# A change to a kernel

A Trainium2 kernel in Tile for eight cores. Each change is traced through the code before it is run; then its result is given, and at the end why.

## The inputs

From the reference program:

~~~python
D_MODEL = 2048
BATCH = 1
SEQ = 512
DEPTH = 1
HEAD_DIM = 64
N_HEADS_A = 16
N_HEADS_B = 16
N_KV_B = 2
REP_B = N_HEADS_B // N_KV_B
D_A = N_HEADS_A * HEAD_DIM
D_B = N_HEADS_B * HEAD_DIM
D_KV_B = N_KV_B * HEAD_DIM
D_MIX = D_A + D_B
IN_COLS = 3 * D_A + D_B + 2 * D_KV_B
N_ALIBI = N_HEADS_A + N_HEADS_B
DILATED_CFG = ((128, 1), (512, 4), (2048, 16))
SWA_WINDOW = 128
BLK = 128
D_FF = -(-(8 * D_MODEL) // (3 * 256)) * 256
EPS = 1e-6
kernel_name = "hybrid_dilated_swa_sink_alibi"
_drawn_inputs = setup_float32
def setup_float32(seed: int = 0) -> dict:
    key = jax.random.key(0)
    ks = jax.random.split(key, 12)
    f32 = jnp.float32
    x = jax.random.normal(ks[0], (BATCH, SEQ, D_MODEL), f32)
    attn_norm = 1.0 + 0.05 * jax.random.normal(ks[1], (DEPTH, D_MODEL), f32)
    w_in = jax.random.normal(ks[2], (DEPTH, D_MODEL, IN_COLS), f32) * D_MODEL ** -0.5
    sinks = 0.5 * jax.random.normal(ks[3], (DEPTH, N_HEADS_B), f32)
    out_norm_a = 1.0 + 0.05 * jax.random.normal(ks[4], (DEPTH, D_A), f32)
    out_norm_b = 1.0 + 0.05 * jax.random.normal(ks[5], (DEPTH, D_B), f32)
    w_out = jax.random.normal(ks[6], (DEPTH, D_MIX, D_MODEL), f32) * D_MIX ** -0.5
    ffn_norm = 1.0 + 0.05 * jax.random.normal(ks[7], (DEPTH, D_MODEL), f32)
    w_gate = jax.random.normal(ks[8], (DEPTH, D_MODEL, D_FF), f32) * D_MODEL ** -0.5
    w_up = jax.random.normal(ks[9], (DEPTH, D_MODEL, D_FF), f32) * D_MODEL ** -0.5
    w_down = jax.random.normal(ks[10], (DEPTH, D_FF, D_MODEL), f32) * D_FF ** -0.5
    final_norm = 1.0 + 0.05 * jax.random.normal(ks[11], (D_MODEL,), f32)
    return {"x": x, "attn_norm": attn_norm, "w_in": w_in, "sinks": sinks,
            "out_norm_a": out_norm_a, "out_norm_b": out_norm_b, "w_out": w_out,
            "ffn_norm": ffn_norm, "w_gate": w_gate, "w_up": w_up, "w_down": w_down,
            "final_norm": final_norm}
def setup_float32(seed=0):
    import zlib
    import numpy as np
    out = dict(_drawn_inputs(seed))
    spreads = {}
    factors = {}
    for name, (base, spread) in spreads.items():
        noise = np.random.default_rng([zlib.crc32(name.encode()), seed]).standard_normal(out[name].shape)
        drawn = base * np.exp(spread * noise) if base else spread * noise
        out[name] = __import__('jax').numpy.asarray(drawn.astype(out[name].dtype))
    for name, factor in factors.items():
        out[name] = (out[name] * factor).astype(out[name].dtype)
    return out
def setup_inputs():
    return {k: jnp.asarray(v).astype(jnp.bfloat16) for k, v in setup_float32(0).items()}
~~~

## The kernel

This version passes the check below. Parts that the changes do not touch are left out, as marked.

~~~python
import contextlib
import numpy as np
from concourse import mybir
import concourse.bass as bass
from concourse.masks import make_identity
ALL = ("core_a", "core_b", "hbm")
BF = mybir.dt.bfloat16
F32 = mybir.dt.float32
ACT = mybir.ActivationFunctionType
ALU = mybir.AluOpType
AX = mybir.AxisListType
ET = mybir.EngineType
# ... lines 13 to 15 left out
def input_shard_spec():
    return {
        "sinks": (None, ALL),
        "out_norm_a": (None, ALL),
        "out_norm_b": (None, ALL),
        "w_out": (None, None, ALL),
        "ffn_norm": (None, ALL),
        "w_gate": (None, None, ALL),
        "w_up": (None, None, ALL),
# ... lines 25 to 27 left out
def tables():
# ... lines 29 to 31 left out
    mult = ((dist <= 128).astype(np.float64) + (dist % 4 == 0) + (dist % 16 == 0)) * (dist >= 0)
    lnm = np.where(mult > 0, np.log(np.maximum(mult, 1e-9)), NEG).astype(np.float32)
# ... lines 34 to 36 left out
    sl = np.stack([[-sa[2 * c], -sa[2 * c + 1], -sb[2 * c], -sb[2 * c + 1]] for c in range(8)])
    return lnm, np.broadcast_to(sl[:, None, :], (8, 128, 4)).astype(np.float32).copy()
# ... lines 39 to 50 left out
def kernel(tc, ins, outs):
    nc = tc.nc
    G = [list(range(8))]
    x = ins["x"][0]
    w_in = ins["w_in"][0]
# ... lines 56 to 59 left out
    def after(later, earlier):
        tc.add_manual_dep(later.ins, earlier.ins.name,
                          mybir.DependencyInfo(mybir.DependencyClass.Sync, mybir.DependencyReason.DATA), reason="order")
    with contextlib.ExitStack() as st:
        st.enter_context(tc.manual_schedule(engines={ET.PE, ET.DVE, ET.Activation, ET.Pool, ET.SP}))
        pool = st.enter_context(tc.sbuf_pool(name="sb", bufs=1))
        rot = st.enter_context(tc.sbuf_pool(name="rot", bufs=3))
# ... lines 67 to 72 stand in the diff
        def bank(tag, shape, dt=F32):
            return psum.tile(shape, dt, tag=tag, name=tag, bufs=nbufs[tag])
        GX = pool.tile([128, 4, 8, 260], BF, name="GX")
        G2 = pool.tile([128, 4, 8, 258], BF, name="G2")
        AC = pool.tile([128, 2, 5, 8, 256], BF, name="AC")
# ... lines 78 to 86 stand in the diff
            tc.collective(replica_groups=G, shared_outs=[t[:] for t in (GX, G2, AC, AR)], sems=24)
        )
        sems = list(cc.sems)
        def bcast(dst, src, pattern, sizes=None):
            sem = sems.pop(0)
            inc = cc.remote_dma_broadcast_einops(dst.bitcast(F32), src.bitcast(F32), remote_sem=sem, repeat=pattern,
                                                 sizes=sizes)
            trig = cc.last_trigger
# ... lines 95 to 126 stand in the diff
        nc.sync.dma_start(out=snk[:], in_=ins["sinks"][:, :].to_broadcast([128, 2]))
        ld_wa(3)
        for kc in range(2):
            nc.sync.dma_start(out=wkv[:, 8 * kc:8 * kc + 8, :], in_=wv[:, 8 * kc:8 * kc + 8, 4096:4352])
# ... lines 131 to 143 stand in the diff
        def load_up_block(b, p, gate, names=("w_gate", "w_up")):
            lo, hi = 256 * b, min(704, 256 * b + 256)
            for n in names:
                w = p.tile([128, 16, hi - lo], BF, name=f"{n}{b}", bufs=1)
                wgu[n, b] = w
                for q in range(2):
                    d = nc.sync.dma_start(out=w[:, 8 * q:8 * q + 8, :],
                                          in_=ins[n][0].rearrange("(k p) c -> p k c", p=128)[:, 8 * q:8 * q + 8, lo:hi])
                    if gate is not None:
                        after(d, gate)
        warm = pool.tile([128, 512], BF, name="warm")
        nc.vector.memset(warm[:], 0.5)
        idb = pool.tile([128, 128], BF, name="idb")
        make_identity(nc, idb[:])
        idf = pool.tile([128, 128], F32, name="idf")
        make_identity(nc, idf[:])
        onf = pool.tile([128, 128], F32, name="onf")
        nc.vector.memset(onf[:], 1.0)
        onb = pool.tile([128, 1], BF, name="onb")
# ... lines 163 to 169 stand in the diff
            w = int(np.prod(dst.shape[1:]))
            nc.gpsimd.tensor_scalar(out=dst, in0=src, scalar1=1.0 / n, scalar2=EPS, op0=ALU.mult, op1=ALU.add)
            nc.gpsimd.tensor_tensor(out=dst, in0=dst, in1=mhalf[:, 0:w], op=ALU.pow)
        def bc_rows(dst, rstd, n):
            ps = bank("S", [128, 128 * n])
            for t in range(n):
                dg = rot.tile([128, 128], F32, name="dg")
                nc.vector.tensor_scalar(out=dg[:], in0=idf[:], scalar1=rstd[:, t:t + 1], scalar2=None, op0=ALU.mult)
                nc.tensor.matmul(ps[:, t * 128:(t + 1) * 128], onf[:], dg[:], start=True, stop=True)
            nc.scalar.copy(out=dst, in_=ps[:])
        nc.gpsimd.iota(dist, pattern=[[-1, 512]], base=384, channel_multiplier=1,
                       allow_small_or_imprecise_dtypes=True)
        mA = [attn.tile([128, 512], F32, name=f"mA{h}") for h in range(2)]
        mB = [attn.tile([128, 256], F32, name=f"mB{h}") for h in range(2)]
        nsk = pool.tile([128, 2], F32, name="nsk")
        LB0 = [attn.tile([128, 129], F32, name=f"LBz{h}") for h in range(2)]
        LB = [[attn.tile([128, 257], F32, name=f"LB{h}{i}") for i in range(2)] for h in range(2)]
        def biases():
            nc.vector.tensor_scalar(out=nsk[:], in0=snk[:], scalar1=-1.0, scalar2=None, op0=ALU.mult)
            for h in range(2):
                nc.vector.tensor_copy(out=LB0[h][:, 128:129], in_=nsk[:, h:h + 1])
                for i in range(2):
                    nc.vector.tensor_copy(out=LB[h][i][:, 256:257], in_=nsk[:, h:h + 1])
                nc.vector.scalar_tensor_tensor(out=mA[h][:], in0=dist, scalar=slc[:, h:h + 1], in1=lnm,
                                               op0=ALU.mult, op1=ALU.add)
                nc.gpsimd.tensor_scalar(out=mB[h][:], in0=dist[:, 256:512], scalar1=slc[:, 2 + h:3 + h], scalar2=None,
                                        op0=ALU.mult)
                nc.gpsimd.affine_select(out=mB[h][:], in_=mB[h][:], compare_op=ALU.is_ge, fill=NEG, base=128,
                                        pattern=[[-1, 256]], channel_multiplier=1)
                nc.gpsimd.affine_select(out=mB[h][:], in_=mB[h][:], compare_op=ALU.is_ge, fill=NEG, base=-1,
                                        pattern=[[1, 256]], channel_multiplier=-1)
        ssq = pool.tile([128, 4, 4], F32, name="ssq")
        rstd1 = pool.tile([128, 4], F32, name="rstd1")
        r1bc = attn.tile([128, 512], F32, name="r1bc")
        qT, kT, vA = [attn.tile([128, 512], BF, name=n) for n in ("qTa", "kTa", "vA")]
        qTb, kTb = [attn.tile([128, 512], BF, name=n) for n in ("qTb", "kTb")]
        vB = attn.tile([128, 256], BF, name="vB")
        acc = {}
        def x_tr(t, kh):
# ... lines 209 to 223 stand in the diff
            if n == 1:
                rstd_from(rstd1[:, ts], ssq[:, ts, 0], D)
            else:
                nc.vector.reduce_sum(out=rstd1[:, ts], in_=ssq[:, ts, 0:n], axis=AX.X)
                rstd_from(rstd1[:, ts], rstd1[:, ts], D)
        def qkv_a(kc, hf):
# ... lines 230 to 236 stand in the diff
                    nc.tensor.matmul(qk[:, 0, :], wA[0][:, k, :], r, start=k == 0, stop=k == 15, skip_group_check=True)
                    nc.tensor.matmul(qk[:, 1, :], wA[1][:, k, :], r, start=False, stop=k == 15, skip_group_check=True)
                    for t in range(2):
                        nc.tensor.matmul(v[:, t, :], xT[:, k, 256 * hf + t * 128:256 * hf + (t + 1) * 128],
                                         wA[2][:, k, :], start=(k == 0 and t == 0), stop=k == 15,
                                         skip_group_check=True)
                if kc == 3:
                    hs = slice(256 * hf, 256 * hf + 256)
                    nc.vector.scalar_tensor_tensor(out=qT[:, hs], in0=qk[:, 0, :], scalar=0.125, in1=r1bc[:, hs],
                                                   op0=ALU.mult, op1=ALU.mult)
                    nc.vector.tensor_tensor(out=kT[:, hs], in0=qk[:, 1, :], in1=r1bc[:, hs], op=ALU.mult)
                    for t in range(2):
                        nc.scalar.mul(vA[:, 256 * hf + t * 128:256 * hf + (t + 1) * 128], v[:, t, :],
                                      rstd1[:, 2 * hf + t:2 * hf + t + 1])
            return f
        wg = acf[:, 12288:14336].rearrange("p (k i c) -> p k i c", k=16, i=2)
        vTb = acf[:, 14336:14848]
        def kv_prep(kc):
# ... lines 255 to 292 stand in the diff
                    k0 = 0 if is_a else max(0, t - 1)
                    nb = t + 1 - k0
                    nk = nb * 128
                    nm = rot.tile([128, 2], F32, name="nm", bufs=4)
                    ss = rot.tile([128, 2], F32, name="ss", bufs=4)
                    sps, Ls, Ps = [], [], []
                    for h in range(2):
                        hp = slice(64 * h, 64 * h + 64)
                        sp = bank("S", [128, 512])
                        nc.tensor.matmul(sp[:, 0:nk], q[hp, t * 128:(t + 1) * 128], k[hp, k0 * 128:k0 * 128 + nk],
                                         start=True, stop=True)
# ... lines 304 to 310 stand in the diff
                            bias, init, ne = mB[h][:, 256 - nk:256], nsk[:, h:h + 1], nk + 1
                        nc.vector.tensor_tensor_reduce(out=L[:, 0:nk], in0=sps[h][:, 0:nk], in1=bias, scale=-1.0,
                                                       scalar=init, op0=ALU.add, op1=ALU.min,
                                                       accum_out=nm[:, h:h + 1])
                        P = attn.tile([128, 513], BF, name="P", bufs=4)
                        nc.scalar.activation(out=P[:, 0:ne], in_=L[:, 0:ne], func=ACT.Exp, bias=nm[:, h:h + 1],
                                             scale=-1.0, accum_out=ss[:, h:h + 1])
                        Ps.append(P)
                    st8[t] = (k0, nb, nk, Ps, ss)
                return f
            def s1b(t):
                def f():
                    k0, nb, nk, Ps, ss = st8[t]
                    nc.vector.reciprocal(out=ss[:], in_=ss[:])
                    Pns = []
                    for h in range(2):
                        Pn = attn.tile([128, 512], BF, name="Pn", bufs=4)
                        nc.vector.tensor_scalar(out=Pn[:, 0:nk], in0=Ps[h][:, 0:nk], scalar1=ss[:, h:h + 1],
                                                scalar2=None, op0=ALU.mult)
                        Pns.append(Pn)
                    st8[t] = (k0, nb, nk, Pns)
                return f
            def s2(t):
                def f():
                    k0, nb, nk, Ps = st8[t]
                    pt = bank("PT", [128, 2, nk], BF)
                    for h in range(2):
                        for b in range(nb):
                            nc.tensor.transpose(pt[:, h, b * 128:(b + 1) * 128], Ps[h][:, b * 128:(b + 1) * 128], idb[:])
                    pts = attn.tile([128, 2, 512], BF, name="pts", bufs=2)
                    nc.vector.tensor_copy(out=pts[:, 0, 0:nk], in_=pt[:, 0, :])
                    nc.scalar.copy(out=pts[:, 1, 0:nk], in_=pt[:, 1, :])
                    st8[t] = (k0, nb, pts)
                return f
            def s3(t):
                def f():
                    k0, nb, pts = st8[t]
                    if t % 2 == 0:
                        st8["sq"] = attn.tile([128, 256], BF, name="sq", bufs=2)
                        st8["sd"] = attn.tile([128, 2, 130], BF, name="sd", bufs=4)
                    sq, sd = st8["sq"], st8["sd"]
                    po = bank("po", [128, 128])
                    for h in range(2):
                        hp = slice(64 * h, 64 * h + 64)
                        for b in range(nb):
                            kb = k0 + b
                            vv = (v[:, kb * 128 + 64 * h:kb * 128 + 64 * h + 64] if is_a
                                  else v[:, kb * 64:kb * 64 + 64])
                            nc.tensor.matmul(po[hp, :], vv, pts[:, h, b * 128:(b + 1) * 128], start=b == 0,
                                             stop=b == nb - 1)
                    i = t % 2
                    nc.scalar.activation(out=sq[:, 128 * i:128 * i + 128], in_=po[:], func=ACT.Square)
                    nc.vector.tensor_scalar(out=sd[:, i, 0:128], in0=po[:], scalar1=gc[:, gcol:gcol + 1], scalar2=None,
                                            op0=ALU.mult)
                return f
            def s4():
                sq, sd = st8["sq"], st8["sd"]
                pq = bank("po", [128, 2])
                for i in range(2):
                    nc.tensor.matmul(pq[:, i:i + 1], sq[:, 128 * i:128 * i + 128], onb[:], start=True, stop=True)
                nc.scalar.copy(out=sd[:, :, 128:130].bitcast(F32).rearrange("p t o -> p (t o)"), in_=pq[:])
                gw = GX[:, go + hf, :, :]
                trig[is_a, hf] = bcast(gw, sd[:].rearrange("p t f -> p (t f)"), "R p f -> S p R f")
            return {"s1": s1, "s1b": s1b, "s2": s2, "s3": s3, "s4": s4}
        x1 = pool.tile([128, 4, 256], F32, name="x1")
        rab = pool.tile([128, 2, 4], F32, name="rab")
        def w_out(hf):
            st8 = {}
            def part(t, i):
                def f():
                    if t % 2 == 0:
                        st8[i] = bank("mm", [128, 2, 256])
                    for r in range(8):
                        o = 130 * (t % 2)
                        nc.tensor.matmul(st8[i][:, t % 2, :], GX[:, 2 * i + hf, r, o:o + 128], wo[:, 8 * i + r, :], start=r == 0,
                                         stop=r == 7)
                return f
            def stats(i):
                def f():
                    for t in (2 * hf, 2 * hf + 1):
                        o = 130 * (t % 2) + 128
                        nc.vector.reduce_sum(out=rab[:, i, t:t + 1],
                                             in_=GX[:, 2 * i + hf, :, o:o + 2].bitcast(F32).rearrange("p r o -> p (r o)"), axis=AX.X)
                    ts = slice(2 * hf, 2 * hf + 2)
                    rstd_from(rab[:, i, ts], rab[:, i, ts], 1024)
                return f
            def fin_a(t):
                def f():
                    nc.vector.scalar_tensor_tensor(out=x1[:, t, :], in0=st8[0][:, t % 2, :], scalar=rab[:, 0, t:t + 1],
                                                   in1=xo[:, t, :], op0=ALU.mult, op1=ALU.add)
                return f
            def finx(t):
                def f():
                    x1b = rot.tile([128, 256], BF, name="x1b", bufs=2)
                    nc.vector.scalar_tensor_tensor(out=x1b[:], in0=st8[1][:, t % 2, :], scalar=rab[:, 1, t:t + 1],
                                                   in1=x1[:, t, :], op0=ALU.mult, op1=ALU.add)
                    st8["x", t] = x1b
                return f
            def fint(t):
# ... lines 410 to 440 stand in the diff
            for t in (2 * hf, 2 * hf + 1):
                nc.vector.reduce_sum(out=rstd2[:, t:t + 1],
                                     in_=G2[:, t, :, 256:258].bitcast(F32).rearrange("p r o -> p (r o)"), axis=AX.X)
# ... lines 444 to 450 stand in the diff
            def mm(i, k0):
# ... lines 452 to 458 stand in the diff
                                         start=k == 0, stop=k == 15)
                return f
# ... lines 461 to 475 stand in the diff
                    g, u = gs[0:64, 0, :], gs[0:64, 1, :]
                nc.scalar.activation(out=sl[0:n], in_=g, func=ACT.Silu)
                nc.vector.tensor_tensor(out=ac[0:n], in0=sl[0:n], in1=u, op=ALU.mult)
                if j < 5:
                    bcast(AC[:, hf, j, :, :], ac[:], "R p f -> S p R f")
                else:
                    bcast(AR[:, hf, :, :], ac[0:64], "R (a b) f -> S (R a) b f", {"a": 16, "b": 4})
            ps = [mm(0, 0), mm(0, 8)] + ([mm(1, 0), mm(1, 8)] if j < 5 else [])
            last = ps.pop()
            return ps + [lambda: (last(), fin())]
        s3 = pool.tile([128, 4, 258], BF, name="s3")
        rf = pool.tile([128, 4], F32, name="rf")
        def down(t, lp, wd):
            pd = bank("mm", [128, 256])
            ts = slice((t % 2) * 128, (t % 2) * 128 + 128)
            for j in range(5):
                for r in range(8):
                    nc.tensor.matmul(pd[:], AC[:, t // 2, j, r, ts], wd[:, j, r, :], start=(j == 0 and r == 0), stop=False)
            for b in range(4):
# ... lines 495 to 501 stand in the diff
        def finish(t, lp):
            nc.vector.reduce_sum(out=rf[:, t:t + 1],
                                 in_=X2[:, t, :, 256:258].bitcast(F32).rearrange("p r o -> p (r o)"),
                                 axis=AX.X)
            rstd_from(rf[:, t:t + 1], rf[:, t:t + 1], D)
            ot = lp.tile([128, 8, 256], BF, name="ot")
            nc.vector.tensor_scalar(out=ot[:], in0=X2[:, t, :, 0:256], scalar1=rf[:, t:t + 1],
                                    scalar2=None, op0=ALU.mult)
            nc.sync.dma_start(out=out[t * 128:(t + 1) * 128, :], in_=ot[:].rearrange("p r c -> p (r c)"))
        def dummy(n):
            def f():
                ps = bank("po", [128, 512])
                for _ in range(n):
                    nc.tensor.matmul(ps[:], warm[:, 0:128], warm[:], start=True, stop=True)
# ... lines 516 to 651 stand in the diff
            if t > 0:
                finish(t - 1, lp)
        finish(3, lp)
~~~

## The check

Each version is built for the chip and then run in the instruction-level simulator with its race detector on. The run must end, and the outputs must be finite and agree with the reference within bounds. A version can fail by a data race, a semaphore race, a deadlock, NaN or inf, wrong values, a read of memory that it has not written, or a refusal by the build. The simulator fills memory that was never written with NaN and refuses most reads of bytes that still belong to an earlier tile. Tile gives a tile its slot at its first write; tiles of one tag take their slots in the order in which the code first writes them, while other ready work may be reordered; a deadlock over slots is found when the kernel is built.

## Change 1, to the kernel above

~~~diff
--- before.py
+++ after.py
@@ -67,6 +67,7 @@
         attn_cm = tc.sbuf_pool(name="attn", bufs=1, side="right")
         attn = attn_cm.__enter__()
         psum = st.enter_context(tc.psum_pool(name="ps", bufs=1))
+        upl = st.enter_context(tc.sbuf_pool(name="upl", bufs=2))
         early_cm = tc.sbuf_pool(name="early", bufs=1)
         early = early_cm.__enter__()
         nbufs = {"mm": 3, "S": 2, "PT": 2, "po": 1}
@@ -78,9 +79,10 @@
         AR = pool.tile([128, 2, 4, 256], BF, name="AR")
         wd = pool.tile([128, 6, 8, 256], BF, name="wd")
         wdf = wd[:].rearrange("p j r f -> p (j r f)")
-        xs = wdf[:, 0:8192].rearrange("p (t d) -> p t d", t=4)
-        wkv = wdf[:, 8192:12288].rearrange("p (k c) -> p k c", k=16)
-        xT = AC[:].rearrange("p h j r f -> p (h j r f)")[:, 0:8192].rearrange("p (k s) -> p k s", k=16)
+        acf = AC[:].rearrange("p h j r f -> p (h j r f)")
+        xT = wdf[:, 0:8192].rearrange("p (k s) -> p k s", k=16)
+        xs = [wdf[:, 8192:10240], wdf[:, 10240:12288], acf[:, 0:2048], acf[:, 2048:4096]]
+        wkv = acf[:, 4096:8192].rearrange("p (k c) -> p k c", k=16)
         g2f = G2[:].rearrange("p t r f -> p (t r f)")
         X2 = GX[:].rearrange("p i r f -> p (i r f)")[:, 0:8256].rearrange("p (t r f) -> p t r f", t=4, r=8)
         cc = st.enter_context(
@@ -95,32 +97,31 @@
             cc.wait_inc(sem, inc, acquire=[dst])
             return trig
         xv = x.rearrange("(t p) d -> p t d", p=128)
-        wA = [g2f[:, 2048 * i:2048 * i + 2048].rearrange("p (k c) -> p k c", k=16) for i in range(3)]
-        acf = AC[:].rearrange("p h j r f -> p (h j r f)")
+        wA = [g2f[:, 4128 + 2048 * i:4128 + 2048 * i + 2048].rearrange("p (k c) -> p k c", k=16) for i in range(2)]
+        wA.append(acf[:, 16896:18944].rearrange("p (k c) -> p k c", k=16))
         wA.append(acf[:, 10240:12288].rearrange("p (k c) -> p k c", k=16))
         wv = w_in.rearrange("(k p) c -> p k c", p=128)
-        gains = early.tile([20, 128], BF, name="gains")
+        gains = early.tile([16, 128], BF, name="gains")
+        gain2 = early.tile([4, 128], BF, name="gain2")
         aux = AR[:].rearrange("p h b f -> p (h b f)").bitcast(F32)
         lnm, dist = aux[:, 0:512], aux[:, 512:1024]
         slc = pool.tile([128, 4], F32, name="slc")
         snk = pool.tile([128, 2], BF, name="snk")
         def ld_x(t):
-            nc.sync.dma_start(out=xs[:, t, :], in_=xv[:, t, :])
+            nc.sync.dma_start(out=xs[t], in_=xv[:, t, :])
         def ld_wa(kc):
             for i in range(3):
                 nc.sync.dma_start(out=wA[i][:, 4 * kc:4 * kc + 4, :],
                                   in_=wv[:, 4 * kc:4 * kc + 4, bass.ds(pid * 128 + 1024 * i, 128)])
         nc.scalar.dma_start(out=gains[0:16, :], in_=ins["attn_norm"][0].rearrange("(k p) -> k p", p=128))
-        nc.scalar.dma_start(out=gains[16:17, :], in_=ins["out_norm_a"][:, :])
-        nc.scalar.dma_start(out=gains[17:18, :], in_=ins["out_norm_b"][:, :])
-        nc.scalar.dma_start(out=gains[18:20, :], in_=ins["ffn_norm"][0].rearrange("(k p) -> k p", p=128))
+        nc.scalar.dma_start(out=gain2[0:1, :], in_=ins["out_norm_a"][:, :])
+        nc.scalar.dma_start(out=gain2[1:2, :], in_=ins["out_norm_b"][:, :])
+        nc.scalar.dma_start(out=gain2[2:4, :], in_=ins["ffn_norm"][0].rearrange("(k p) -> k p", p=128))
         ld_x(0)
         ld_x(1)
         pid = nc.sync.partition_id()
         ld_wa(0)
-        ld_x(2)
         ld_wa(1)
-        ld_x(3)
         ld_wa(2)
         nc.sync.dma_start(out=lnm, in_=lnm_d[:, :])
         nc.sync.dma_start(out=slc[:], in_=sl_d[bass.ds(pid, 1), :, :].rearrange("o p f -> (o p) f"))
@@ -131,13 +132,16 @@
         for kc in range(2):
             nc.sync.dma_start(out=wA[3][:, 8 * kc:8 * kc + 8, :],
                               in_=wv[:, 8 * kc:8 * kc + 8, bass.ds(pid * 128 + 3072, 128)])
+        ld_x(2)
+        ld_x(3)
         wo = pool.tile([128, 16, 256], BF, name="wo")
         xo = pool.tile([128, 4, 256], BF, name="xo")
         gf = pool.tile([128, 256], BF, name="gf")
-        def ld_wo():
+        def ld_wo(gate):
             for q in range(2):
-                nc.sync.dma_start(out=wo[:, 8 * q:8 * q + 8, :],
-                                  in_=ins["w_out"][0].rearrange("(k p) c -> p k c", p=128)[:, 8 * q:8 * q + 8, :])
+                d = nc.sync.dma_start(out=wo[:, 8 * q:8 * q + 8, :],
+                                      in_=ins["w_out"][0].rearrange("(k p) c -> p k c", p=128)[:, 8 * q:8 * q + 8, :])
+                after(d, gate)
             nc.sync.dma_start(out=xo[:], in_=xv[:, :, bass.ds(pid * 256, 256)])
             nc.sync.dma_start(out=gf[:], in_=ins["final_norm"][:].rearrange("(o c) -> o c", o=1).to_broadcast([128, 256]))
         wgu = {}
@@ -163,7 +167,7 @@
         nc.vector.memset(onb[:], 1.0)
         mhalf = pool.tile([128, 4], F32, name="mhalf")
         nc.vector.memset(mhalf[:], -0.5)
-        gc = pool.tile([128, 20], F32, name="gc")
+        gc = pool.tile([128, 4], F32, name="gc")
         gcb = pool.tile([128, 16], BF, name="gcb")
         mhs = pool.tile([128, 1], F32, name="mhs")
         def rstd_from(dst, src, n):
@@ -209,15 +213,15 @@
             def f():
                 tp = bank("PT", [128, 8, 128], BF)
                 for k in range(8):
-                    nc.tensor.transpose(tp[:, k, :], xs[:, t, (8 * kh + k) * 128:(8 * kh + k + 1) * 128], idb[:])
+                    nc.tensor.transpose(tp[:, k, :], xs[t][:, (8 * kh + k) * 128:(8 * kh + k + 1) * 128], idb[:])
                 nc.vector.tensor_tensor(out=xT[:, 8 * kh:8 * kh + 8, t * 128:(t + 1) * 128], in0=tp[:],
                                         in1=gcb[:, 8 * kh:8 * kh + 8].unsqueeze(2).to_broadcast([128, 8, 128]),
                                         op=ALU.mult)
             return f
         def x_sq(t, q, n):
             w = D // n
-            junk = rot.tile([128, 2048], BF, name="junk", bufs=1)
-            nc.scalar.activation(out=junk[:, 0:w], in_=xs[:, t, q * w:(q + 1) * w], func=ACT.Square,
+            junk = acf[:, 14848:16896]
+            nc.scalar.activation(out=junk[:, 0:w], in_=xs[t][:, q * w:(q + 1) * w], func=ACT.Square,
                                  accum_out=ssq[:, t, q:q + 1])
         def x_rstd(hf, n):
             ts = slice(2 * hf, 2 * hf + 2)
@@ -230,7 +234,7 @@
             def f():
                 if kc == 0:
                     acc["qk", hf] = bank("mm", [128, 2, 256])
-                    acc["v", hf] = bank("po" if hf else "mm", [128, 2, 128])
+                    acc["v", hf] = bank("mm", [128, 2, 128])
                 qk, v = acc["qk", hf], acc["v", hf]
                 for k in range(4 * kc, 4 * kc + 4):
                     r = xT[:, k, 256 * hf:256 * hf + 256]
@@ -255,38 +259,43 @@
             ks = slice(8 * kc, 8 * kc + 8)
             for i in range(2):
                 nc.gpsimd.tensor_copy(out=wg[:, ks, i, :], in_=wkv[:, ks, bass.ds(grp * 64 + 128 * i, 64)])
-        def kv(c):
+        def kv(c, hf):
             def f():
+                hs = slice(256 * hf, 256 * hf + 256)
                 if c == 0:
-                    acc["kv"] = bank("mm", [128, 512])
+                    acc["kv"] = bank("mm", [128, 256])
                 p = acc["kv"]
-                for k in range(4 * c, 4 * c + 4):
-                    nc.tensor.matmul(p[:], wg[:, k, :, :].rearrange("p a b -> p (a b)"), xT[:, k, :], start=k == 0,
+                for k in range(8 * c, 8 * c + 8):
+                    nc.tensor.matmul(p[:], wg[:, k, :, :].rearrange("p a b -> p (a b)"), xT[:, k, hs], start=k == 0,
                                      stop=k == 15)
-                if c == 3:
-                    nc.vector.tensor_tensor(out=kTb[0:64, :], in0=p[0:64, :], in1=r1bc[0:64, :], op=ALU.mult)
-                    nc.vector.tensor_tensor(out=vTb[64:128, :], in0=p[64:128, :], in1=r1bc[64:128, :], op=ALU.mult)
-                    nc.vector.tensor_copy(out=kTb[64:128, :], in_=kTb[0:64, :])
+                if c == 1:
+                    nc.scalar.copy(out=vTb[64:128, hs], in_=p[64:128, :])
+                    nc.vector.tensor_tensor(out=kTb[0:64, hs], in0=p[0:64, :], in1=r1bc[0:64, hs], op=ALU.mult)
+                    nc.vector.tensor_copy(out=kTb[64:128, hs], in_=kTb[0:64, hs])
             return f
-        def vb():
-            tp = bank("PT", [128, 4, 64], BF)
-            for t in range(4):
-                nc.tensor.transpose(tp[:, t, :], vTb[64:128, t * 128:(t + 1) * 128], idb[64:128, 64:128])
-            nc.scalar.copy(out=vB[:].rearrange("p (t f) -> p t f", t=4), in_=tp[:])
-        def q_b(c):
+        def vb(hf):
+            tp = bank("PT", [128, 2, 64], BF)
+            for i in range(2):
+                t = 2 * hf + i
+                nc.tensor.transpose(tp[:, i, :], vTb[64:128, t * 128:(t + 1) * 128], idb[64:128, 64:128])
+            for i in range(2):
+                t = 2 * hf + i
+                nc.scalar.mul(vB[:, t * 64:(t + 1) * 64], tp[:, i, :], rstd1[:, t:t + 1])
+        def q_b(c, hf):
             def f():
+                hs = slice(256 * hf, 256 * hf + 256)
                 if c == 0:
-                    acc["qb"] = bank("mm", [128, 512])
-                for k in range(4 * c, 4 * c + 4):
-                    nc.tensor.matmul(acc["qb"][:], wA[3][:, k, :], xT[:, k, :], start=k == 0, stop=k == 15)
-                if c == 3:
-                    nc.vector.scalar_tensor_tensor(out=qTb[:], in0=acc["qb"][:], scalar=0.125, in1=r1bc[:],
+                    acc["qb"] = bank("mm", [128, 256])
+                for k in range(8 * c, 8 * c + 8):
+                    nc.tensor.matmul(acc["qb"][:], wA[3][:, k, :], xT[:, k, hs], start=k == 0, stop=k == 15)
+                if c == 1:
+                    nc.vector.scalar_tensor_tensor(out=qTb[:, hs], in0=acc["qb"][:], scalar=0.125, in1=r1bc[:, hs],
                                                    op0=ALU.mult, op1=ALU.mult)
             return f
         trig = {}
         def attention(is_a, hf):
             q, k, v = (qT, kT, vA) if is_a else (qTb, kTb, vB)
-            go, gcol = (0, 16) if is_a else (2, 17)
+            go, gcol = (0, 0) if is_a else (2, 1)
             st8 = {}
             def s1(t):
                 def f():
@@ -304,7 +313,7 @@
                         sps.append(sp)
                     for h in range(2):
                         if is_a:
-                            L = attn.tile([128, 512], F32, name="L", bufs=4)
+                            L = attn.tile([128, 512], F32, name="L", bufs=3)
                             bias, init, ne = mA[h][:, 512 - nk:512], 3e38, nk
                         else:
                             L = LB0[h] if t == 0 else LB[h][t % 2]
@@ -410,31 +419,25 @@
                 def f():
                     x1b = st8["x", t]
                     s2 = rot.tile([128, 258], BF, name="s2", bufs=4)
-                    junk = rot.tile([128, 2048], BF, name="junk", bufs=1)
+                    junk = rot.tile([128, 256], BF, name="junk", bufs=2)
                     nc.scalar.activation(out=junk[:, 0:256], in_=x1b[:], func=ACT.Square,
                                          accum_out=s2[:, 256:258].bitcast(F32))
                     tp = bank("PT", [128, 256], BF)
                     for c in range(2):
                         nc.tensor.transpose(tp[:, c * 128:(c + 1) * 128], x1b[:, c * 128:(c + 1) * 128], idb[:])
-                    nc.vector.tensor_scalar(out=s2[:, 0:128], in0=tp[:, 0:128], scalar1=gc[:, 18:19],
+                    nc.vector.tensor_scalar(out=s2[:, 0:128], in0=tp[:, 0:128], scalar1=gc[:, 2:3],
                                             scalar2=None, op0=ALU.mult)
-                    nc.vector.tensor_scalar(out=s2[:, 128:256], in0=tp[:, 128:256], scalar1=gc[:, 19:20],
+                    nc.vector.tensor_scalar(out=s2[:, 128:256], in0=tp[:, 128:256], scalar1=gc[:, 3:4],
                                             scalar2=None, op0=ALU.mult)
                     trig["x1", t] = bcast(G2[:, t, :, :], s2[:], "R p f -> S p R f")
                 return f
             def finr(t):
                 nc.vector.scalar_tensor_tensor(out=x1[:, t, :], in0=st8[1][:, t % 2, :], scalar=rab[:, 1, t:t + 1],
                                                in1=x1[:, t, :], op0=ALU.mult, op1=ALU.add)
-            def fin():
-                finx(a)()
-                finx(b)()
-                fint(a)()
-                fint(b)()
-                finr(a)
-                finr(b)
             a, b = 2 * hf, 2 * hf + 1
             return {"A": [part(a, 0), part(b, 0)], "SA": stats(0), "FA": [fin_a(a), fin_a(b)], "SB": stats(1),
-                    "B": [part(a, 1), part(b, 1)], "F": fin}
+                    "B": [part(a, 1), part(b, 1)], "X": [finx(a), finx(b)], "T": [fint(a), fint(b)],
+                    "R": lambda: (finr(a), finr(b))}
         rstd2 = pool.tile([128, 4], F32, name="rstd2")
         r2bc = pool.tile([128, 2, 256], F32, name="r2bc")
         def up_stats(hf):
@@ -444,7 +447,7 @@
             ts = slice(2 * hf, 2 * hf + 2)
             rstd_from(rstd2[:, ts], rstd2[:, ts], D)
             bc_rows(r2bc[:, hf, :], rstd2[:, ts], 2)
-        def up(j, hf, lp, wr):
+        def up(j, hf):
             st8 = {}
             def rhs(k):
                 return G2[:, 2 * hf:2 * hf + 2, k // 2, (k % 2) * 128:(k % 2) * 128 + 128]
@@ -452,7 +455,7 @@
                 def f():
                     if i == 0 and k0 == 0:
                         st8["p"] = bank("mm", [128, 2, 256] if j < 5 else [128, 1, 256])
-                    w = wr if j == 5 else wgu[("w_gate", "w_up")[i], j // 2]
+                    w = wgu["wr"] if j == 5 else wgu[("w_gate", "w_up")[i], j // 2]
                     for k in range(k0, k0 + 8):
                         lw = w[:, k, :] if j == 5 else w[:, k, (j % 2) * 128:(j % 2) * 128 + 128]
                         nc.tensor.matmul(st8["p"][:, i, :].rearrange("p (t f) -> p t f", t=2), lw, rhs(k),
@@ -461,15 +464,15 @@
             def fin():
                 p = st8["p"]
                 n = 128 if j < 5 else 64
-                sl = lp.tile([128, 256], BF, name="sl")
-                ac = lp.tile([128, 256], BF, name="ac", bufs=3)
+                sl = upl.tile([128, 256], BF, name="sl")
+                ac = upl.tile([128, 256], BF, name="ac", bufs=3)
                 if j < 5:
-                    gs = lp.tile([128, 2, 256], F32, name="gs")
+                    gs = upl.tile([128, 2, 256], F32, name="gs")
                     nc.vector.tensor_tensor(out=gs[:], in0=p[:],
                                             in1=r2bc[:, hf:hf + 1, :].to_broadcast([128, 2, 256]), op=ALU.mult)
                     g, u = gs[:, 0, :], gs[:, 1, :]
                 else:
-                    gs = lp.tile([128, 2, 256], F32, name="gs")
+                    gs = upl.tile([128, 2, 256], F32, name="gs")
                     nc.vector.tensor_tensor(out=gs[0:64, 0, :], in0=p[0:64, 0, :], in1=r2bc[0:64, hf, :], op=ALU.mult)
                     nc.vector.tensor_tensor(out=gs[0:64, 1, :], in0=p[64:128, 0, :], in1=r2bc[64:128, hf, :],
                                             op=ALU.mult)
@@ -495,7 +498,7 @@
                 nc.tensor.matmul(pd[:], AR[:, t // 2, b, ts], wd[:, 5, b, :], start=False, stop=b == 3)
             x2 = lp.tile([128, 256], F32, name="x2")
             nc.vector.tensor_tensor(out=x2[:], in0=pd[:], in1=x1[:, t, :], op=ALU.add)
-            junk = rot.tile([128, 2048], BF, name="junk", bufs=1)
+            junk = rot.tile([128, 256], BF, name="junk", bufs=2)
             nc.scalar.activation(out=junk[:, 0:256], in_=x2[:], func=ACT.Square, accum_out=s3[:, t, 256:258].bitcast(F32))
             nc.vector.tensor_tensor(out=s3[:, t, 0:256], in0=x2[:], in1=gf[:], op=ALU.mult)
             bcast(X2[:, t, :, :], s3[:, t, :], "R p f -> S p R f")
@@ -516,136 +519,160 @@
             return f
         grp = nc.gpsimd.partition_id() // 4
         dummy(6)()
-        gps = bank("S", [128, 20], BF)
-        nc.tensor.transpose(gps[:], gains[:], idb[0:20, 0:20])
-        nc.vector.tensor_copy(out=gcb[:], in_=gps[:, 0:16])
-        nc.vector.tensor_copy(out=gc[:], in_=gps[:])
+        gps = bank("S", [128, 16], BF)
+        nc.tensor.transpose(gps[:], gains[:], idb[0:16, 0:16])
+        nc.vector.tensor_copy(out=gcb[:], in_=gps[:])
         x_tr(0, 0)()
         x_sq(0, 0, 1)
+        x_tr(0, 1)()
         x_tr(1, 0)()
-        x_tr(0, 1)()
         x_sq(1, 0, 1)
         x_tr(1, 1)()
         x_rstd(0, 1)
+        gps2 = bank("S", [128, 4], BF)
+        nc.tensor.transpose(gps2[:], gain2[:], idb[0:4, 0:4])
+        nc.vector.tensor_copy(out=gc[:], in_=gps2[:])
+        dummy(2)()
+        qkv_a(0, 0)()
+        dummy(2)()
+        qkv_a(1, 0)()
+        bc_rows(r1bc[:, 0:256], rstd1[:, 0:2], 2)
+        dummy(2)()
+        qkv_a(2, 0)()
+        biases()
+        dummy(2)()
+        qkv_a(3, 0)()
         kv_prep(0)
         kv_prep(1)
-        qkv_a(0, 0)()
-        x_tr(2, 0)()
-        x_tr(2, 1)()
-        x_sq(2, 0, 1)
-        qkv_a(1, 0)()
-        bc_rows(r1bc[:, 0:256], rstd1[:, 0:2], 2)
-        x_tr(3, 0)()
-        x_tr(3, 1)()
-        x_sq(3, 0, 1)
-        x_rstd(1, 1)
-        qkv_a(0, 1)()
-        qkv_a(2, 0)()
-        biases()
-        qkv_a(1, 1)()
-        qkv_a(3, 0)()
         A = [attention(True, h) for h in range(2)]
         B = [attention(False, h) for h in range(2)]
+        w0, w1 = w_out(0), w_out(1)
         def S(X, n, t):
             X[t // 2][n](t)()
         S(A, "s1", 0)
-        bc_rows(r1bc[:, 256:512], rstd1[:, 2:4], 2)
-        qkv_a(2, 1)()
         S(A, "s1", 1)
+        dummy(2)()
         S(A, "s1b", 0)
-        qkv_a(3, 1)()
         S(A, "s2", 0)
-        S(A, "s1", 2)
         S(A, "s1b", 1)
-        kv(0)()
+        kv(0, 0)()
         S(A, "s3", 0)
         S(A, "s2", 1)
-        kv(1)()
-        S(A, "s1", 3)
-        S(A, "s1b", 2)
+        kv(1, 0)()
         S(A, "s3", 1)
-        kv(2)()
+        vb(0)
+        q_b(0, 0)()
         A[0]["s4"]()
-        S(A, "s2", 2)
-        S(A, "s1b", 3)
-        kv(3)()
-        S(A, "s3", 2)
-        S(A, "s2", 3)
-        q_b(0)()
-        q_b(1)()
-        S(A, "s3", 3)
-        vb()
-        q_b(2)()
-        q_b(3)()
-        A[1]["s4"]()
-        ld_wo()
-        load_up_block(0, pool, None)
-        load_up_block(1, pool, trig[True, 0], ("w_gate",))
-        load_up_block(1, pool, trig[True, 1], ("w_up",))
-        w0, w1 = w_out(0), w_out(1)
+        q_b(1, 0)()
+        ld_wo(trig[True, 0])
         S(B, "s1", 0)
+        x_tr(2, 0)()
         S(B, "s1", 1)
         S(B, "s1b", 0)
         S(B, "s2", 0)
-        S(B, "s1", 2)
+        x_tr(2, 1)()
         S(B, "s1b", 1)
+        S(B, "s3", 0)
+        S(B, "s2", 1)
+        x_sq(2, 0, 1)
+        x_tr(3, 0)()
+        x_tr(3, 1)()
+        S(B, "s3", 1)
+        qkv_a(0, 1)()
+        B[0]["s4"]()
+        x_sq(3, 0, 1)
+        x_rstd(1, 1)
+        load_up_block(0, pool, trig[False, 0])
+        qkv_a(1, 1)()
         w0["SA"]()
         w0["A"][0]()
-        S(B, "s3", 0)
-        S(B, "s2", 1)
-        S(B, "s1", 3)
-        S(B, "s1b", 2)
-        S(B, "s3", 1)
         w0["A"][1]()
-        S(B, "s2", 2)
-        B[0]["s4"]()
-        S(B, "s1b", 3)
         w0["FA"][0]()
         w0["FA"][1]()
+        bc_rows(r1bc[:, 256:512], rstd1[:, 2:4], 2)
+        qkv_a(2, 1)()
+        qkv_a(3, 1)()
+        S(A, "s1", 2)
+        kv(0, 1)()
+        w0["SB"]()
+        w0["B"][0]()
+        w0["B"][1]()
+        w0["X"][0]()
+        w0["X"][1]()
+        S(A, "s1b", 2)
+        kv(1, 1)()
+        w0["T"][0]()
+        w0["T"][1]()
+        S(A, "s2", 2)
+        S(A, "s1", 3)
+        q_b(0, 1)()
+        w0["R"]()
+        S(A, "s3", 2)
+        S(A, "s1b", 3)
+        vb(1)
+        q_b(1, 1)()
+        S(A, "s2", 3)
+        S(B, "s1", 2)
+        S(A, "s3", 3)
+        S(B, "s1b", 2)
+        S(B, "s1", 3)
+        A[1]["s4"]()
+        load_up_block(1, pool, trig["x1", 1], ("w_gate",))
+        load_up_block(1, pool, trig[True, 1], ("w_up",))
+        S(B, "s2", 2)
+        S(B, "s1b", 3)
+        up_stats(0)
+        U = {(j, h): up(j, h) for h in range(2) for j in range(6)}
+        u = U[0, 0]
+        u[0]()
+        S(B, "s3", 2)
+        S(B, "s2", 3)
+        u[1]()
+        S(B, "s3", 3)
+        nc.scalar.activation(out=mhs[:], in_=onf[:, 0:1], func=ACT.Silu)
+        u[2]()
+        B[1]["s4"]()
+        early_cm.__exit__(None, None, None)
+        attn_cm.__exit__(None, None, None)
+        lp = st.enter_context(tc.sbuf_pool(name="lp", bufs=2, side="right", reuse_waits="tile"))
+        wgu["wr"] = wr = lp.tile([128, 16, 128], BF, name="wr", bufs=1)
+        u[3]()
         w1["SA"]()
         w1["A"][0]()
-        S(B, "s3", 2)
-        S(B, "s2", 3)
-        S(B, "s3", 3)
-        nc.scalar.activation(out=mhs[:], in_=onf[:, 0:1], func=ACT.Silu)
         w1["A"][1]()
         w1["FA"][0]()
         w1["FA"][1]()
-        B[1]["s4"]()
-        w0["SB"]()
-        w0["B"][0]()
-        w0["B"][1]()
-        w0["F"]()
-        early_cm.__exit__(None, None, None)
-        attn_cm.__exit__(None, None, None)
-        lp = st.enter_context(tc.sbuf_pool(name="lp", bufs=2, side="right", reuse_waits="tile"))
-        wr = lp.tile([128, 16, 128], BF, name="wr", bufs=1)
+        for f in U[1, 0]:
+            f()
         w1["SB"]()
-        for f in w1["B"]:
-            f()
-        w1["F"]()
+        w1["B"][0]()
+        w1["B"][1]()
+        w1["X"][0]()
+        w1["X"][1]()
+        u = U[2, 0]
+        u[0]()
+        w1["T"][0]()
+        w1["T"][1]()
+        w1["R"]()
+        u[1]()
+        u[2]()
+        u[3]()
         load_up_block(2, lp, trig["x1", 3])
-        dummy(6)()
-        up_stats(0)
-        for j in range(2):
-            for f in up(j, 0, lp, wr):
-                f()
         nc.gpsimd.tensor_copy(out=wr[:, :, 0:64], in_=wgu["w_gate", 2][:, :, 128:192])
         nc.gpsimd.tensor_copy(out=wr[:, :, 64:128], in_=wgu["w_up", 2][:, :, 128:192])
         wdv = ins["w_down"][0].rearrange("(r f) c -> r f c", r=8)
         for r in range(8):
             d = nc.sync.dma_start(out=wd[:, 0:5, r, :], in_=wdv[r, 0:640, :].rearrange("(j p) c -> p j c", p=128))
-            after(d, trig["x1", 3])
         for r in range(8):
             d = nc.sync.dma_start(out=wd[16 * r:16 * r + 16, 5, 0:4, :],
                                   in_=wdv[r, 640:704, :].rearrange("(a b) c -> a b c", b=4))
-        for j in range(2, 6):
-            for f in up(j, 0, lp, wr):
+        for j in range(3, 6):
+            for f in U[j, 0]:
                 f()
             if j == 4:
                 up_stats(1)
         for j in range(6):
-            for f in up(j, 1, lp, wr):
+            for f in U[j, 1]:
                 f()
         for t in range(4):
             down(t, lp, wd)
~~~

### Trace

1. The hunks in order.
 - A pool `upl` opens between `ps` and `early`.
 - `xT`, `xs`, `wkv` move between `wd` and `AC`. `wA[0..1]` move to the tail of `G2`, `wA[2]` to `AC`.
 - `gains` splits into `gains` and `gain2`, and `gc` shrinks to 4 columns.
 - The SP loads are reordered and gated.
 - `junk` moves to `AC` early and shrinks to 256 later. The `v` accumulator uses tag "mm".
 - `kv`, `vb`, `q_b` become per half. `L` drops to 3 buffers.
 - `fin` splits into X, T, R. `up` takes tiles from `upl` and `wgu["wr"]`.
 - The main order is interleaved, and the gate on the `wd` loads goes.

2. Aliases, in bf16 elements.
 - `AC` holds 2*5*8*256 = 20480: xs[2] 0:2048, xs[3] 2048:4096, wkv 4096:8192, wA[3] 10240:12288, wg 12288:14336, vTb 14336:14848, junk 14848:16896, wA[2] 16896:18944. These are disjoint.
 - `wd` holds 12288: xT 0:8192, xs[0] 8192:10240, xs[1] 10240:12288.
 - `G2` has a t stride of 8*258 = 2064, so 4128 is the start of t=2. wA[0..1] end at 8224, below 8256.

3. Can a peer's broadcast land on live bytes?
 - `U[0,0]` writes `AC[:,0,0]` = 0:2048 (xs[2]). Its sender has read `G2` t=0,1 from every core, and each core sends those in `w0["T"]`. On that core PE has issued `x_tr(2,*)` and `x_tr(3,*)` earlier, and ACT ran both `x_sq` before the Square that fills `s2[:, 256:258]`. The Trainium skill states that ACT is strict FIFO and that matmuls complete in program order.
 - `U[1,0]` hits xs[3], under the same chain.
 - `U[2,0]` and `U[3,0]` hit wkv, read by Pool in `kv_prep`. Its `wg` result feeds `kv(0,0)` and `kv(1,0)`, which precede `w0["T"]` on PE.
 - Half 1: `U[0,1]` hits 10240:12288 (wA[3], last read in `q_b(1,1)`), and later j hit wg, vTb, junk, wA[2]. Their senders need x1 t=2,3 from all cores, sent after `w1["T"]`, behind every such read.

4. Does x1 t=0,1 destroy weights? It writes `G2` 0:4128; wA[0] starts at 4128. `w1["T"]` overwrites t=2,3, but needs `B[1]["s4"]` data of every core. Each core's `qkv_a(3,1)` stands before that on PE. No overlap in time.

5. `wd` loads lost `after(d, trig["x1", 3])`. `wd`, `xT` and `xs[0..1]` are slices of one tile, so the write after read on `xT` (last reader `q_b(1,1)`) is tracked. The tile is local and takes no remote write, so the gate was not a safety wait.

6. PSUM "mm", 3 slots, in first-write order.
 - qk0, v0, kv(0), qb(0) in qk0's slot; qk1 and v1 in the next two; w0 A in qb's slot, whose reader ends `q_b(1,0)`.
 - Is w0 A stuck? `FA` frees it, and `qkv_a(3,1)` frees qk1 and v1 before `kv(0,1)`.
 - kv(0,1) takes w0 A's slot, w0 B and `q_b(0,1)` those of qk1 and v1. At that point three are live.
 - `kv(1,1)` has already closed the kv bank, so `U[0,0]` takes it. `w1["A"]` takes w0 B's bank after `w0["R"]`.
 - U[1,0], w1 B and U[2,0] follow on the banks of q_b, U[0,0] and w1 A, each already read.
 Nothing needs a slot whose release stands later in code.

7. Other tags.
 - "po" has one buffer: a `dummy(2)` bank has no reader, and every `s3` bank is read by its own ACT and DVE lines.
 - "S" has two: each `s1` takes two and reads both; `gps2` and `bc_rows` read theirs at once.
 - "P" has four: A 0,1 fill them; `s1b` 0,1 release them before `S(B, "s1", 0)` is reached. Half 1 never holds more than four.
 - `L` with 3: `s1` uses two and Exp reads both within the same call.
 - "Pn", "pts", "sq", "sd" are written and read in pairs in the new order.

8. Values of `vb`. `vTb` is now unscaled, and `nc.scalar.mul(vB[...], tp[:, i, :], rstd1[:, t:t + 1])` scales after the transpose, where tokens lie on partitions, which is `rstd1`'s layout. `kTb` and `qTb` use `r1bc[:, hs]`; the half-0 columns are written before `qkv_a(3,0)`, the half-1 columns before `qkv_a(2,1)`. B at t=2 has k0=1 and reads columns 128:384, filled by `kv(1,0)` and `kv(1,1)`. A PSUM bf16 read by ACT is legal.

9. Gains. `gain2` rows 0, 1, 2:4 become `gc` columns 0, 1, 2, 3. The uses are gcol 0 and 1, then 2:3 and 3:4. `gc` is written from `gps2` before `s3` or `fint`. `gcb` takes all 16 columns of `gps` before `x_tr`.

10. Late names. `wgu["wr"]` is set before `U[5,0]` runs, since lookup is inside `mm`. `U[2,0]` needs block 1, loaded on SP after `trig["x1", 1]` and `trig[True, 1]`, both recorded before the call. `ld_wo` waits on `trig[True, 0]`, and `load_up_block(0, ...)` on `trig[False, 0]`, made just above. These triggers do not need the weights they gate, so there is no cycle. Broadcasts stay 2+2+4+12+4 = 24, equal to `sems=24`.

11. X, T, R: `finx` reads `x1` after `FA`, and `finr` overwrites it only after both X calls. `attn` closes after `B[1]["s4"]`; nothing later names an attn tile, and `lp` carries `reuse_waits="tile"`.

12. Space, bytes per partition, with 32-byte padding.
 - sb: GX 16640, G2 16512, AC 40960, AR 4096, wd 24576, wo 8192, xo 2048, gf 512, four 8192 weight tiles, warm 1024, idb 256, idf 512, onf 512, x1 4096, r2bc 2048, s3 2080, small ones 448: 157280.
 - rot: dg 1536, nm and ss 256, x1b 1024, s2 2176, junk 1024: 6016.
 - upl: sl 1024, ac 1536, gs 4096: 6656. early: 512.
 - attn: masks 6144, LB0 and LB 5312, r1bc 2048, q/k/v 5632, L 6144, P 4224, Pn 4096, pts 4096, sq 1024, sd 2176: 40896.
 The total is 211360 against about 208 KiB, so about 1,500 remain. A fourth `L` would have exceeded it.
 The `lp` set (wr 4096, block 2 12288, x2 2048, ot 8192) is 26624, under attn's 40896.

13. Weighing: no fault followed from the printed lines. The riskiest new access is the remote write of `U[0,0]` over xs[2] on a peer, closed by that peer's `trig["x1", t] = bcast(G2[:, t, :, :], ...)`, issued behind its reads. The thin margin of about 1,500 bytes is the next risk. The forecast is a pass.

Verdict before the run: it passes the check (chance of passing: 77 in 100).

### Result

The version passed the check.

## Why change 1 passed

A near version failed with a data race:

~~~text
concourse.bass_interp.WorkerRaceCondition: Worker process crashed during simulation: 1 (exit code 1), 2 (exit code 1), 3 (exit code 1), 4 (exit code 1), 5 (exit code 1), 6 (exit code 1), 7 (exit code 1), 8 (exit code 1)
Worker 1 raised bass_rust.RaceCondition: Multi-core race on G2_115: prior op issued by core 0, current op issued by core 1 (detected on core 0)
WRITE(G2_115) without proper synchronization with prior op READ(G2_115) which is core 0 PE instruction #467, but this WRITE is only synchronized with core 0 PE instructions through #466.
[cut]
~~~

From that version to this one (the hunks that bear on the fault; 4 others are left out):

~~~diff
--- before.py
+++ after.py
@@ -97,6 +98,6 @@
             return trig
         xv = x.rearrange("(t p) d -> p t d", p=128)
-        wA = [g2f[:, 2048 * i:2048 * i + 2048].rearrange("p (k c) -> p k c", k=16) for i in range(3)]
-        acf = AC[:].rearrange("p h j r f -> p (h j r f)")
+        wA = [g2f[:, 4128 + 2048 * i:4128 + 2048 * i + 2048].rearrange("p (k c) -> p k c", k=16) for i in range(2)]
+        wA.append(acf[:, 16896:18944].rearrange("p (k c) -> p k c", k=16))
         wA.append(acf[:, 10240:12288].rearrange("p (k c) -> p k c", k=16))
         wv = w_in.rearrange("(k p) c -> p k c", p=128)
~~~

The weak point is where the weights sit in `G2`, which peers rewrite with `bcast(G2[:, t, :, :], s2[:], ...)`. The new order puts `qkv_a(1, 1)` to `qkv_a(3, 1)` after `B[0]["s4"]()`. That broadcast, from all eight cores, is what a peer's `w0["B"]` needs before it sends x1 for t=0 and t=1.

The near version kept `wA` at `2048 * i`, so all of `wA[0]` and `wA[1]` (0:4096), and the first 32 elements of `wA[2]`, lay in elements 0:4128, the slices t=0,1. Core 1 could know that core 0's PE had reached the matmuls of `s4`, and nothing later. That fits the message: the write is ordered through #466, the read is #467. Likely #467 is the first matmul of `qkv_a(1, 1)`, reading `wA[0]`; the message does not name the line.

Here `g2f[:, 4128 + 2048 * i:...]` puts `wA[0]` and `wA[1]` in 4128:8224, inside t=2,3. Those are rewritten only after `w1["T"]`, which needs `B[1]["s4"]` of every core; that stands behind `qkv_a(3, 1)` on PE. `wA[2]` moves to `AC`, half 1, rewritten later still.

In the kernel before the change the old placement was safe because every `qkv_a` preceded both `A[0]["s4"]()` and `B[0]["s4"]()`. The deciding rule, that a remote write must be ordered after the owner's last read, comes from the message; matmul order from the Trainium skill's TensorE page.

On a chip. No chip run of this version is shown, and a pass in the simulator leaves that open.

The trace in hindsight. The forecast was right. Step 4 decided it: x1 t=0,1 covers 0:4128, `wA[0]` starts at 4128, and t=2,3 waits on `B[1]["s4"]`. Step 6 is false in "At that point three are live": when `q_b(0, 1)` takes its bank, `kv(1, 1)` has already issued the readers of the kv bank, so two are in use, `w0["B"]` and `q_b`. The byte total of step 12 recounts to 211360, over printed tiles only. Step 13 named xs[2] as the riskiest write, whereas the near run broke on `G2`. The pass settles, for the build and simulator, the thin space margin and the slot orders of steps 6 and 7.

To carry over. When work is reordered around a broadcast, check for each local tile aliased onto a buffer that peers write that its last read or write still stands before the send that lets the peers write that slice, and that this send is ordered after it.
